# A change to a kernel

A Trainium2 kernel in Tile for eight cores. Each change is traced through the code before it is run; then its result is given, and at the end why.

## The inputs

From the reference program:

~~~python
D_MODEL = 1024
BATCH = 1
SEQ = 1024
DEPTH = 2
MIX_W = 256
N_BRANCH = 4
GM_CHUNK = 128
GM_GROUPS = 4
GM_GD = MIX_W // GM_GROUPS
ATT_HEADS = 4
ATT_HD = MIX_W // ATT_HEADS
DIL_PATTERNS = ((128, 1), (512, 4), (2048, 16))
ATT_BLOCK = 64
REL_BUCKETS = 32
REL_MAX_DIST = 1024
ML_HEADS = 4
ML_HD = MIX_W // ML_HEADS
ML_CHUNK = 64
ML_CONV = 3
POOL_WINDOWS = (2, 4, 8, 16)
POOL_GD = MIX_W // len(POOL_WINDOWS)
N_EXPERTS = 16
EXPERT_FF = 1024
EC_FACTOR = 2
DEEPNORM_ALPHA = (2 * DEPTH) ** 0.25
DEEPNORM_BETA = (8 * DEPTH) ** -0.25
LN_EPS = 1e-5
IN_SIZES = (MIX_W, MIX_W,
            3 * MIX_W,
            4 * MIX_W,
            2 * ML_HEADS, 2 * ML_HEADS,
            MIX_W,
            N_BRANCH * D_MODEL)
N_IN = 10 * MIX_W + 4 * ML_HEADS + N_BRANCH * D_MODEL
kernel_name = 'hybrid_gated_mixers_ec_moe_encoder'
_first_inputs = setup_float32
_narrow_inputs = setup_float32
~~~

The reference program's inputs, by name, type and shape, before any split over the cores:

~~~text
x: bfloat16 [1, 1024, 1024]
w_in: bfloat16 [2, 1024, 6672]
b_in: bfloat16 [2, 6672]
gm_ln_g: bfloat16 [2, 256]
gm_ws: bfloat16 [2, 4, 128, 128]
gm_bs: bfloat16 [2, 4, 128]
rel_bias: bfloat16 [32, 4]
ml_conv: bfloat16 [2, 3, 512]
ml_fbias: bfloat16 [2, 2, 4]
ml_norm_g: bfloat16 [2, 256]
pool_w: bfloat16 [2, 4, 64, 64]
pool_scale: bfloat16 [2, 256]
w_branch: bfloat16 [2, 4, 256, 1024]
w_out: bfloat16 [2, 1024, 1024]
ln1_g: bfloat16 [2, 1024]
ln1_b: bfloat16 [2, 1024]
w_router: bfloat16 [2, 1024, 16]
w_e1: bfloat16 [2, 16, 1024, 1024]
w_e3: bfloat16 [2, 16, 1024, 1024]
w_e2: bfloat16 [2, 16, 1024, 1024]
ln2_g: bfloat16 [2, 1024]
ln2_b: bfloat16 [2, 1024]
~~~

## The kernel

This version passes the check below. Parts that the changes do not touch are left out, as marked.

~~~python
import contextlib
import math
import numpy as np
import concourse.bass as bass
from concourse import mybir
from concourse.bass import ds
DBG = None
bf = mybir.dt.bfloat16
f32 = mybir.dt.float32
i32 = mybir.dt.int32
A = mybir.AluOpType
F = mybir.ActivationFunctionType
AX = mybir.AxisListType
G8 = [list(range(8))]
# ... lines 15 to 25 left out
def _bucket_consts():
# ... lines 27 to 34 left out
    mult = (n <= 64).astype(np.float64) + ((d % 4 == 0) & (n <= 256)) + ((d % 16 == 0) & (n <= 1023))
# ... lines 36 to 38 left out
C_SF = 0
C_SB = 4
# ... lines 41 to 46 left out
NCC = 44
def _core_consts():
    cc = np.zeros((8, 128, NCC), np.float32)
    bm = np.zeros((8, 128, 4, 128), np.float32)
    bh = np.zeros((8, 16, 4, 128), np.float32)
    for c in range(8):
# ... lines 53 to 66 left out
        for R in range(8):
            cc[c, :, C_R + R] = 128.0 * R
        for g, w in enumerate((2, 4, 8, 16)):
            for tp in range(128):
                pos = c * 128 + tp
                lo, hi = max(pos - w // 2, 0), min(pos + w // 2, 1024)
                for t in range(lo, hi):
# ... lines 74 to 77 left out
                    elif loc < 0:
                        bh[c, loc + 8, g, tp] += v
                    else:
                        bh[c, 8 + loc - 128, g, tp] += v
                bm[c, tp, g, tp] -= 1.0
    return cc, bm, bh
def kernel(tc, ins, outs):
    nc = tc.nc
    V, S, T, P, SP = nc.vector, nc.scalar, nc.tensor, nc.gpsimd, nc.sync
    def npbf(a):
        import ml_dtypes
        return np.ascontiguousarray(a).astype(ml_dtypes.bfloat16)
    oh, lm = _bucket_consts()
# ... lines 91 to 112 stand in the diff
    ch = pid // 4
    def dbg(name, ap):
        if DBG is None or name not in DBG:
            return
        t = nc.dram_tensor("dbg_" + name, list(ap.shape), ap.dtype)
        P.dma_start(out=t[:], in_=ap)
    def after(inst, dep):
        if dep is not None:
            tc.add_manual_dep(inst.ins, dep.ins.name, mybir.DependencyInfo(mybir.DependencyClass.Sync, mybir.DependencyReason.DATA), reason="prefetch order")
        return inst
    es = contextlib.ExitStack()
    with es:
        cst = es.enter_context(tc.sbuf_pool(name="cst", bufs=1))
# ... lines 126 to 128 left out
        ex = es.enter_context(tc.sbuf_pool(name="ex", bufs=2))
        sm = es.enter_context(tc.sbuf_pool(name="sm", bufs=2))
        psw = es.enter_context(tc.psum_pool(name="psw", bufs=2))
        pss = es.enter_context(tc.psum_pool(name="pss", bufs=4))
        dr = es.enter_context(tc.tile_pool(name="dr", bufs=1, space=bass.MemoryType.DRAM))
        def pw(dt=f32, n=1024):
            return psw.tile([128, n], dt, name="pw")
# ... lines 136 to 142 stand in the diff
            SP.dma_start(out=xn[:, r0:r1, :], in_=ins["x"][0, r0 * 128:r1 * 128, :].rearrange("(r p) d -> p r d", p=128))
        br = cst.tile([128, 1232], bf, name="br")
        P.memset(br[:], 0.0)
        plw = cst.tile([128, 2, 128], bf, name="plw")
        P.memset(plw[:], 0.0)
        ones = cst.tile([128, 512], bf, name="ones")
        V.memset(ones[:], 1.0)
        ifz = cst.tile([128, 2, 2, 16], f32, name="ifz")
        P.memset(ifz[:], 0.0)
        sh = cst.tile([1, 2, 8], f32, name="sh")
        P.memset(sh[:], 0.0)
        msk = cst.tile([1, 2, 8], f32, name="msk")
# ... lines 155 to 174 left out
        def load_bias_nat(l, Q):
# ... lines 176 to 181 left out
            Q.dma_start(out=fb[:], in_=ins["ml_fbias"][l].rearrange("a b -> (a b)").unsqueeze(0))
            P.tensor_tensor(br[0:1, 1224:1232], br[0:1, 1224:1232], fb[:], A.add)
        def load_bias_cols(l, Q):
            bi = ins["b_in"][l]
            bv = bi[512:2304].rearrange("(i c) -> c i", c=256)
            bc = wp.tile([128, 6], bf, name="bc")
            Q.dma_start(out=bc[0:64, 0:2], in_=bv[ds(hd * 64, 64), 0:2], allow_slow_non_contiguous=True)
            Q.dma_start(out=bc[64:128, 0:2], in_=bv[ds(hd * 64, 64), 3:5], allow_slow_non_contiguous=True)
            Q.dma_start(out=bc[:, 2:6], in_=bi[ds(pid * 512 + 2576, 512)].rearrange("(c p) -> p c", p=128), allow_slow_non_contiguous=True)
            bcf = wp.tile([128, 6], f32, name="bcf")
            P.tensor_copy(bcf[:, 0:2], bc[:, 0:2])
            P.tensor_scalar(bcf[:, 2:6], bc[:, 2:6], 0.5, None, A.mult)
# ... lines 194 to 205 stand in the diff
            Q.dma_start(out=gbs[:], in_=ins["gm_bs"][l].rearrange("g p -> p g"), allow_slow_non_contiguous=True)
            glg = wp.tile([128, 256], bf, name="glg")
            Q.dma_start(out=glg[:], in_=ins["gm_ln_g"][l].partition_broadcast(128))
            mng = wp.tile([128, 64], bf, name="mng")
            Q.dma_start(out=mng[:], in_=ins["ml_norm_g"][l, ds(hd * 64, 64)].partition_broadcast(128))
            for b in range(2):
                o = b * 64
                Q.dma_start(out=plw[o:o + 64, :, o:o + 64], in_=ins["pool_w"][l].rearrange("(a b) p q -> b p a q", b=2)[b])
            pls = wp.tile([128, 2], bf, name="pls")
            Q.dma_start(out=pls[:], in_=ins["pool_scale"][l].rearrange("(a p) -> p a", p=128), allow_slow_non_contiguous=True)
            plsf = wp.tile([128, 2], f32, name="plsf")
# ... lines 217 to 223 stand in the diff
            for j, n in enumerate(("ln%d_g" % i, "ln%d_b" % i)):
                after(SP.dma_start(out=t[:, j, :], in_=ins[n][l].partition_broadcast(128)), dep)
            return t
        def load_wad(l):
            t = we.tile([128, 8, 1024], bf, name="wbig")
            SP.dma_start(out=t[:, :, 0:512], in_=wi_of(l)[:, :, 0:512])
            SP.dma_start(out=t[:, :, 512:768], in_=wi_of(l)[:, :, 2320:2576])
            return t
        def load_wg(l, t):
            SP.dma_start(out=t[:, :, 464:976], in_=wi_of(l)[:, :, ds(pid * 512 + 2576, 512)])
        def load_wbr(l, dep=None):
            t = we.tile([128, 8, 1024], bf, name="wbig")
            wb = ins["w_branch"][l]
            after(SP.dma_start(out=t[:, 0:2, :], in_=wb[0].rearrange("(a p) d -> p a d", p=128)), dep)
            after(SP.dma_start(out=t[0:64, 2:6, :], in_=wb[1].rearrange("(a p) d -> p a d", p=64)), dep)
            after(SP.dma_start(out=t[64:128, 2:6, :], in_=wb[2].rearrange("(a p) d -> p a d", p=64)), dep)
            after(SP.dma_start(out=t[:, 6:8, :], in_=wb[3].rearrange("(a p) d -> p a d", p=128)), dep)
            return t
        def load_big(src, dep=None):
            t = we.tile([128, 8, 1024], bf, name="wbig")
            src = src.rearrange("(k p) d -> p k d", p=128)
            for z in range(4):
# ... lines 246 to 295 stand in the diff
            W["wo"] = load_big(ins["w_out"][0])
            W["e", 0, 1] = load_big(ins["w_e1"][0, 0])
        def rstd_of(mv, n, eps=EPS):
            r = sm.tile([128, n], f32, name="rstd")
            V.tensor_scalar(r[:], mv, eps, None, A.add)
            P.tensor_tensor(r[:], r[:], mhalf[:].to_broadcast([128, n]), A.pow)
            return r
        def residual_ln(z_src, g, b, outb, scale=1.0):
            st = sm.tile([128, 2, 6], f32, name="st")
            for z in range(2):
                zs = slice(z * 512, (z + 1) * 512)
                V.scalar_tensor_tensor(xres[:, zs], xres[:, zs], ALPHA * scale, z_src[z], A.mult, A.add)
# ... lines 308 to 311 left out
            for z in range(2):
                zs = slice(z * 512, (z + 1) * 512)
                V.scalar_tensor_tensor(xres[:, zs], xres[:, zs], mv[:, 0:1], g[:, zs], A.subtract, A.mult)
            for z in range(2):
                zs = slice(z * 512, (z + 1) * 512)
                V.scalar_tensor_tensor(outb[:, zs], xres[:, zs], r[:, 0:1], b[:, zs], A.mult, A.add)
            def finish():
                V.scalar_tensor_tensor(xres[:], xres[:], r[:, 0:1], b, A.mult, A.add)
            return finish
        def transpose_block(src, dst):
            pt = p1((128, 8, 128), bf)
            for k in range(8):
# ... lines 324 to 329 stand in the diff
            xo = act.tile([128, 8, 128], bf, name="xo")
            xT = act.tile([128, 8, 8, 128], bf, name="xT")
            if l == 0:
                for R in range(8):
                    pt = p1((128, 8, 128), bf)
                    for k in range(8):
                        T.transpose(pt[:, k, :], xn[:, R, k * 128:(k + 1) * 128], ident)
                    if R % 2:
                        S.copy(xT[:, R, :, :], pt[:])
                    else:
                        V.tensor_copy(xT[:, R, :, :], pt[:])
                V.tensor_copy(xo[:], xT[:, ds(pid, 1), :, :].rearrange("p a k t -> p (a k) t"))
            else:
                transpose_block(xb, xo)
                with tc.collective(replica_groups=G8, shared_outs=[xT[:]], sems=1) as cc_:
                    inc = cc_.remote_dma_broadcast_einops(
                        xT[:].rearrange("p r k t -> p r (k t)"), xo[:].rearrange("p k t -> p (k t)"),
                        remote_sem=cc_.sems[0], repeat="R p f -> S p R f")
                    cc_.wait_inc(cc_.sems[0], inc, acquire=[xT[:]])
# ... lines 349 to 371 left out
                V.scalar_tensor_tensor(at[:, 0:256], av[:, 256:512], mv[:, 0:1], W["glg"][:], A.subtract, A.mult)
# ... lines 373 to 381 left out
                    V.scalar_tensor_tensor(ya[:, sl], pm[:, sl], W["gbs"][:, g:g + 1], av[:, sl], A.add, A.mult)
# ... lines 383 to 388 left out
            def branch_d():
# ... lines 390 to 394 left out
                pd = p1((128, 2, 256))
# ... lines 396 to 413 left out
                S.copy(po[0:64, :, :], pp[0:64, :, :])
                S.copy(po[64:128, :, :], pp2[64:128, :, :])
                yield
                pm = p1((128, 2, 128))
                for j in range(2):
                    T.matmul(pm[:, j, :], plw[:, j, :], po[:, j, :], start=True, stop=True)
                for j in range(2):
                    S.mul(yT[:, 2 + j, :], pm[:, j, :], W["pls"][:, j:j + 1])
                yield
            ba = branch_a()
            bd = branch_d()
# ... lines 425 to 432 stand in the diff
                pn = p1((128, 2, 256))
                for z in range(2):
                    R = bp * 2 + z
                    for k in range(8):
                        T.matmul(pn[:, z, 0:208], xT[:, R, k, :], W["wm"][:, k, 256:464], start=(k == 0), stop=False)
                    first_mm = T.matmul(pn[:, z, 0:208], ones[:, 0:128], br[:, 1024:1232], start=False, stop=True)
                V.tensor_copy(ifn[:, bp * 2:bp * 2 + 2, :], pn[:, :, 192:208])
                rp = (fh * 4 + bp * 2) if bp < 2 else (bp * 2 - fh * 4)
                V.tensor_copy(v2[:, ds(rp, 2), :, 0:64], pn[:, :, 0:128].rearrange("p a (b c) -> p a b c", b=2))
                S.activation(oth[:, bp * 2:bp * 2 + 2, :], pn[:, :, 128:192], F.Tanh, scale=0.5)
# ... lines 443 to 447 left out
            acol = act.tile([128, 12], f32, name="acol")
            flo = act.tile([128, 2, 4], f32, name="flo")
            nMb = act.tile([128, 2, 512], f32, name="nMb", tag="C4")
            def chain():
# ... lines 452 to 501 left out
                V.tensor_scalar(acol[:], pcol[:, 0:12], -1.0, None, A.mult)
                S.activation(flo[:].rearrange("p a b -> p (a b)"), pcol[:, 12:20], F.Exp)
                for d_ in range(2):
                    pb2 = p1()
                    gx, c0 = ((gst, C_SF), (gsr, C_SB))[d_]
                    for i in range(4):
                        T.matmul(pb2[:, i * 128:(i + 1) * 128], ccs[0:16, c0 + i:c0 + i + 1].to_broadcast([16, 128]), gx[:, 1, :], start=True, stop=True)
                    S.copy(nMb[:, d_, :], pb2[:])
# ... lines 510 to 530 stand in the diff
                    V.tensor_scalar(dg[64:128, j * 3 + t_, :], ident[64:128, 64:128], W["cw"][64:128, j, t_:t_ + 1], None, A.mult)
            cth = act.tile([128, 1024], bf, name="cth", tag="F2")
            def proj(j):
                pq = pw()
# ... lines 535 to 546 stand in the diff
                    for t_ in range(3):
                        T.matmul(pc[64:128, z * 512:(z + 1) * 512], dg[64:128, j * 3 + t_, :], craw[64:128, j, z * 512 + t_:z * 512 + t_ + 512], start=(t_ == 0), stop=(t_ == 2))
                S.activation(cth[64:128, :], pc[64:128, :], F.Tanh, scale=0.5)
                own, othr = ds(fh * 512, 512), ds(512 - fh * 512, 512)
                if j == 0:
                    V.scalar_tensor_tensor(qBC[64:128, :], cth[64:128, own], 1.0, pc[64:128, own], A.add, A.mult)
                else:
                    V.scalar_tensor_tensor(kBC[64:128, 0:512], cth[64:128, own], 1.0, pc[64:128, own], A.add, A.mult)
                    V.scalar_tensor_tensor(kBC[64:128, 512:1024], cth[64:128, othr], 1.0, pc[64:128, othr], A.add, A.mult)
            ybc = act.tile([128, 4, 128], bf, name="ybc")
            pes, pTs = {}, {}
            def b_logits(i):
                ps = pw()
# ... lines 560 to 568 left out
            def b_trans(i):
                pt = p1((128, 8, 128), bf)
                for k in range(8):
                    T.transpose(pt[:, k, :], pes[i][:, k * 128:(k + 1) * 128], exch)
                pT = sm.tile([128, 8, 128], bf, name="pT")
                V.tensor_copy(pT[:, 0:4, :], pt[:, 0:4, :])
                S.copy(pT[:, 4:8, :], pt[:, 4:8, :])
                pTs[i] = pT
            def b_pv(i):
                for k in range(8):
# ... lines 579 to 641 stand in the diff
                    olo, ohi = (j + 1, 4) if d_ == 0 else (0, j)
# ... lines 643 to 665 stand in the diff
            V.reciprocal(den[:], den[:])
            hs = act.tile([128, 2, 4, 64], f32, name="hs", tag="D4")
            V.tensor_tensor(hs[:], cF[:, :, :, 0:64], den[:].unsqueeze(3).to_broadcast([128, 2, 4, 64]), A.mult)
            V.tensor_tensor(hs[:, 0], hs[:, 0], hs[:, 1], A.add)
            hst = sm.tile([128, 4, 6], f32, name="hst")
            hmv = sm.tile([128, 4, 2], f32, name="hmv")
            for i in range(4):
# ... lines 673 to 679 stand in the diff
            for i in range(4):
                V.tensor_scalar(hs[:, 0, i, :], hs[:, 0, i, :], hmv[:, i, 0:1], r[:, i:i + 1], A.subtract, A.mult)
            V.tensor_tensor(ybc[:, :, 64:128], hs[:, 0], og[:], A.mult)
            dbg("ybc%d" % l, ybc[:])
            pt = p1((128, 4, 128), bf)
            for i in range(4):
                T.transpose(pt[:, i, :], ybc[:, i, :], ident)
            ys = act.tile([128, 8, 128], bf, name="ys", tag="K2")
            V.tensor_copy(ys[:, 0:4, :], pt[:])
            S.copy(ys[:, 4:8, :], pt[:])
            yr = act.tile([128, 8, 128], bf, name="yr", tag="J2")
# ... lines 691 to 718 stand in the diff
            ylc = V.tensor_copy(yl[:], yr[:].rearrange("p (h f) t -> p h f t", f=2)[:, :, ds(ch, 1), :].rearrange("p h f t -> p h (f t)"))
            W["e", 0, 2] = load_big(ins["w_e2"][l, 0], ylc)
            mT = act.tile([128, 8, 128], bf, name="mT", tag="kBC")
            mTf = mT[:].rearrange("p k t -> p (k t)")
            po_ = [p1(), p1()]
            for z in range(2):
                zs = slice(z * 512, (z + 1) * 512)
                merge(1, z)
                V.tensor_tensor(gp[:, 0, zs], gp[:, 0, zs], gp[:, 1, zs], A.add)
                merge(2, z)
# ... lines 729 to 736 stand in the diff
            transpose_block(x1b, x1T)
            pl = p1((128, 16))
            for k in range(8):
                T.matmul(pl[:], x1T[:, k, :], W["wr"][:, k, :], start=(k == 0), stop=(k == 7))
            nmx = sm.tile([128, 1], f32, name="nmx")
            V.tensor_reduce(nmx[:], pl[:], AX.X, A.max, negate=True)
            aff = sm.tile([128, 16], f32, name="aff")
            ssum = sm.tile([128, 1], f32, name="ssum")
            S.activation(aff[:], pl[:], F.Exp, bias=nmx[:, 0:1], accum_out=ssum[:])
            V.reciprocal(ssum[:], ssum[:])
            V.tensor_scalar(aff[:], aff[:], ssum[:, 0:1], 1e-30, A.mult, A.max)
# ... lines 748 to 761 left out
            with tc.collective(replica_groups=G8, shared_outs=[kall[:]], sems=1) as cc_:
                inc = cc_.remote_dma_broadcast_einops(kall[:], kT[:], remote_sem=cc_.sems[0], repeat="R p f -> S p R f")
                cc_.wait_inc(cc_.sems[0], inc, acquire=[kall[:]])
            xa = act.tile([128, 8, 1024], bf, name="xT")
            with tc.collective(replica_groups=G8, shared_outs=[xa[:]], sems=1) as cc_:
                inc = cc_.remote_dma_broadcast_einops(xa[:], x1b[:], remote_sem=cc_.sems[0], repeat="R p f -> S p R f")
                cc_.wait_inc(cc_.sems[0], inc, acquire=[xa[:]])
# ... lines 769 to 771 left out
            for z in (1, 0):
                for j in range(2):
                    T.matmul(pkb[j][:, z * 512:(z + 1) * 512], selb[:, j:j + 1].to_broadcast([48, 128]), kall[:, z * 4:(z + 1) * 4, :], start=True, stop=True)
                if z:
                    pkc = p1((128, 8, 2))
                    for R in range(8):
                        T.matmul(pkc[:, R, :], kall[:, R, :], selb[:], start=True, stop=True)
            kc = act.tile([128, 8, 2], f32, name="kc")
            V.tensor_copy(kc[:], pkc[:])
            nkc = act.tile([128, 8, 2], f32, name="nkc")
            V.tensor_scalar(nkc[:], kc[:], -1.0, None, A.mult)
            khl = act.tile([128, 8, 2, 2], bf, name="khl")
            P.tensor_copy(khl[:, :, :, 0], kc[:])
            P.tensor_tensor(khl[:, :, :, 1], kc[:], khl[:, :, :, 0], A.subtract)
# ... lines 786 to 791 stand in the diff
                for j in range(2):
                    cmp = sm.tile([128, 1024], bf, name="cmp", tag=("pe", "pT")[j])
                    if j == 0:
# ... lines 795 to 800 stand in the diff
            V.tensor_copy(rk[:, 0:1, :], rsum[:, :, 0:1].rearrange("p j r -> p r j"))
            V.tensor_tensor(rk[:, 1:8, :], rsum[:, :, 1:8].rearrange("p j r -> p r j"), pcs[:, :, 1:8].rearrange("p j r -> p r j"), A.subtract)
            V.tensor_tensor(rk[:, :, 0], rk[:, :, 0], ccs[:, C_R:C_R + 8], A.add)
            V.tensor_scalar(rk[:, :, 1], rk[:, :, 1], 0.5, 511.5, A.mult, A.add)
            dbg("rk%d" % l, rk[:])
            rkb = act.tile([128, 8, 2], bf, name="rkb")
            V.tensor_copy(rkb[:], rk[:])
            Pm = act.tile([128, 8, 2, 128], bf, name="Pm", tag="B4")
            PT = act.tile([128, 2, 8, 128], bf, name="PT", tag="C4")
# ... lines 810 to 816 stand in the diff
            for kk in range(4):
                if kk % 2:
                    V.tensor_copy(xs[:, kk * 2:kk * 2 + 2, :], pg[kk][:])
                else:
                    S.copy(xs[:, kk * 2:kk * 2 + 2, :], pg[kk][:])
            pgs = psw.tile([128, 2, 2], f32, name="pw")
            for j in range(2):
                for R in range(8):
                    T.matmul(pgs[:, j, :], Pm[:, R, j, :], khl[:, R, j, :], start=(R == 0), stop=(R == 7))
            gts = act.tile([128, 2], f32, name="gts")
            V.tensor_reduce(gts[:], pgs[:], AX.X, A.add)
            for j in range(2):
                pt = psw.tile([128, 8, 128], bf, name="pw")
# ... lines 830 to 862 left out
            crb = [ex.tile([128, 8, 512], bf, name="ex"), ex.tile([128, 2, 8, 256], bf, name="ex")]
            pieces = ((0, 512), (512, 256), (768, 256))
            for c0, w in pieces:
                cs = csb[:, c0 * 8:(c0 + w) * 8].rearrange("p (r d) -> p r d", r=8)
                for R in range(8):
                    pc = p1()
                    for e in range(2):
                        T.matmul(pc[:, 0:w], PT[:, e, R, :], ye[:, e, c0:c0 + w], start=(e == 0), stop=(e == 1))
                    (V.tensor_copy if R % 2 else S.copy)(cs[:, R, :], pc[:, 0:w])
                cr = crb[0][:] if c0 == 0 else crb[1][:, (c0 - 512) // 256, :, :]
                with tc.collective(replica_groups=G8, shared_outs=[cr], sems=1) as cc_:
# ... lines 874 to 879 stand in the diff
                for R in range(8):
                    T.matmul(pf[c0 // 512][:, o:o + w], ident, cr[:, R, :], start=(R == 0), stop=(R == 7))
            xb = act.tile([128, 1024], bf, name="xb")
            ln2_finish = residual_ln([pf[0][:], pf[1][:]], lnp2[:, 0, :], lnp2[:, 1, :], xb)
            if l + 1 < L:
# ... lines 885 to 890 stand in the diff
                load_wg(l + 1, W["wm"])
                W["wad"] = load_wad(l + 1)
        xa = act.tile([128, 8, 1024], bf, name="xT")
        with tc.collective(replica_groups=G8, shared_outs=[xa[:]], sems=1) as cc_:
            inc = cc_.remote_dma_broadcast_einops(xa[:], xb[:], remote_sem=cc_.sems[0], repeat="R p f -> S p R f")
            cc_.wait_inc(cc_.sems[0], inc, acquire=[xa[:]])
        SP.dma_start(out=outs[0][0].rearrange("(r p) d -> p r d", p=128), in_=xa[:])
def _hankel_ap(src):
    return bass.AP(src.tensor, src.offset, [[1, 128], [1, 896]])
~~~

## The check

Each version is built for the chip and then run in the instruction-level simulator with its race detector on. The run must end, and the outputs must be finite and agree with the reference within bounds. A version can fail by a data race, a semaphore race, a deadlock, NaN or inf, wrong values, a read of memory that it has not written, or a refusal by the build. The simulator fills memory that was never written with NaN and refuses most reads of bytes that still belong to an earlier tile. Tile gives a tile its slot at its first write; tiles of one tag take their slots in the order in which the code first writes them, while other ready work may be reordered; a deadlock over slots is found when the kernel is built.

## Change 1, to the kernel above

~~~diff
--- before.py
+++ after.py
@@ -91,22 +91,21 @@
     cc, bm, bh = _core_consts()
     oh_d = nc.inline_tensor(npbf(oh), name="c_oh")
     lm_d = nc.inline_tensor(lm, name="c_lm")
-    cc_d = nc.inline_tensor(cc, name="c_cc")
-    bm_d = nc.inline_tensor(npbf(bm.reshape(8, 128, 512)), name="c_bm")
-    bh_d = nc.inline_tensor(npbf(bh.reshape(8, 16, 512)), name="c_bh")
     eye = np.eye(128, dtype=np.float32)
     idb_d = nc.inline_tensor(npbf(np.concatenate([eye, eye[::-1]], 1)), name="c_idb")
     ti = np.zeros((8, 128, 2), np.int32)
     ti[:, :, 0] = -1024
     ti[:, :, 1] = 1023 - np.arange(1024).reshape(8, 128)
-    ti_d = nc.inline_tensor(ti, name="c_ti")
-    idf_d = nc.inline_tensor(np.concatenate([eye, eye[::-1]], 1), name="c_idf")
-    iot = np.tile(np.arange(128, dtype=np.float32)[None, :], (128, 1))
-    iot_d = nc.inline_tensor(npbf(iot), name="c_iot")
     q = np.arange(128)
     trif = np.where(q[:, None] <= q[None, :], 0.0, -1e30).astype(np.float32)
     trib = np.where(q[:, None] >= q[None, :], 0.0, -1e30).astype(np.float32)
-    tri_d = nc.inline_tensor(np.concatenate([trif, trib], 1), name="c_tri")
+    shared = np.concatenate([eye, eye[::-1], trif, trib], 1)
+    blob_f = np.concatenate([np.broadcast_to(shared, (8, 128, 512)).view(np.int32), np.ascontiguousarray(cc).view(np.int32), ti], 2)
+    bf_d = nc.inline_tensor(np.ascontiguousarray(blob_f).view(np.float32), name="c_blobf")
+    iot = np.broadcast_to(np.arange(128, dtype=np.float32), (8, 128, 128))
+    bhp = np.zeros((8, 128, 512), np.float32)
+    bhp[:, 0:16] = bh.reshape(8, 16, 512)
+    bb_d = nc.inline_tensor(npbf(np.concatenate([iot, bm.reshape(8, 128, 512), bhp], 2)), name="c_blobb")
     pid = nc.partition_id()
     fh = pid % 2
     hd = pid // 2
@@ -136,7 +135,7 @@
         def p1(shape=(128, 512), dt=f32):
             return pss.tile(list(shape), dt, name="p1")
         idb = cst.tile([128, 256], bf, name="idb")
-        S.dma_start(out=idb[:], in_=idb_d[:])
+        SP.dma_start(out=idb[:], in_=idb_d[:])
         ident, exch = idb[:, 0:128], idb[:, 128:256]
         xn = we.tile([128, 8, 1024], bf, name="wbig")
         for r0, r1 in ((0, 1), (1, 2), (2, 4), (4, 6), (6, 8)):
@@ -194,12 +193,14 @@
             Q.dma_start(out=br[0:1, 0:512], in_=ins["b_in"][l:l + 1, 0:512])
             Q.dma_start(out=br[0:1, 512:768], in_=ins["b_in"][l:l + 1, 2320:2576])
             return bcf
-        def load_small(l, Q):
-            w = {}
+        def load_cw(l, Q):
             cw = wp.tile([128, 2, 3], bf, name="cw")
             cv_src = ins["ml_conv"][l].rearrange("t (i c) -> c i t", i=2)
             for i_ in range(2):
                 Q.dma_start(out=cw[64:128, i_, :], in_=cv_src[ds(hd * 64, 64), i_, :], allow_slow_non_contiguous=True)
+            return cw
+        def load_small(l, Q):
+            w = {}
             gws = wp.tile([128, 4, 128], bf, name="gws")
             Q.dma_start(out=gws[:], in_=ins["gm_ws"][l].rearrange("g p q -> p g q"))
             gbs = wp.tile([128, 4], bf, name="gbs")
@@ -217,7 +218,7 @@
             P.tensor_copy(plsf[:], pls[:])
             wr = wp.tile([128, 8, 16], bf, name="wr")
             Q.dma_start(out=wr[:], in_=ins["w_router"][l].rearrange("(k p) e -> p k e", p=128))
-            w.update(cw=cw, gws=gws, gbs=gbs, glg=glg, mng=mng, pls=plsf, wr=wr)
+            w.update(gws=gws, gbs=gbs, glg=glg, mng=mng, pls=plsf, wr=wr)
             return w
         def load_ln(l, i, dep=None):
             t = wp.tile([128, 2, 1024], bf, name="lnp")
@@ -246,50 +247,46 @@
                 after(SP.dma_start(out=t[:, z * 2:z * 2 + 2, :], in_=src[:, z * 2:z * 2 + 2, :]), dep)
             return t
         W = {}
+        oht = ex.tile([32, 2048], bf, name="ex")
+        SP.dma_start(out=oht[:], in_=oh_d[:])
+        rbt = act.tile([32, 1], bf, name="rbt")
+        SP.dma_start(out=rbt[:], in_=ins["rel_bias"][:, ds(hd, 1)], allow_slow_non_contiguous=True)
+        lmt = ex.tile([1, 2048], f32, name="ex")
+        SP.dma_start(out=lmt[:], in_=lm_d[:])
         W["wm"] = load_wm_nat(0)
         load_bias_nat(0, SP)
+        blobf = cst.tile([128, 514 + NCC], f32, name="blobf")
+        SP.dma_start(out=blobf[:], in_=bf_d[ds(pid, 1)].rearrange("a p n -> p (a n)"))
+        idn, exf, tri, ccs = blobf[:, 0:128], blobf[:, 128:256], blobf[:, 256:512], blobf[:, 512:512 + NCC]
+        tis = blobf[:, 512 + NCC:514 + NCC].bitcast(i32)
         load_wm_qk(0, W["wm"])
-        idf = cst.tile([128, 256], f32, name="idf")
-        P.dma_start(out=idf[:], in_=idf_d[:])
-        idn, exf = idf[:, 0:128], idf[:, 128:256]
-        ccs = cst.tile([128, NCC], f32, name="ccs")
-        P.dma_start(out=ccs[:], in_=cc_d[ds(pid, 1)].rearrange("a p n -> p (a n)"))
-        W["bcf"] = load_bias_cols(0, P)
-        oht = ex.tile([32, 2048], bf, name="ex")
-        P.dma_start(out=oht[:], in_=oh_d[:])
-        rbt = act.tile([32, 1], bf, name="rbt")
-        P.dma_start(out=rbt[:], in_=ins["rel_bias"][:, ds(hd, 1)], allow_slow_non_contiguous=True)
-        lmt = ex.tile([1, 2048], f32, name="ex")
-        P.dma_start(out=lmt[:], in_=lm_d[:])
-        W.update(load_small(0, P))
-        tis = cst.tile([128, 2], i32, name="tis")
-        P.dma_start(out=tis[:], in_=ti_d[ds(pid, 1)].rearrange("a p n -> p (a n)"))
+        W["bcf"] = load_bias_cols(0, SP)
+        W["cw"] = load_cw(0, SP)
+        load_wg(0, W["wm"])
+        blobb = cst.tile([128, 1152], bf, name="blobb")
+        SP.dma_start(out=blobb[:], in_=bb_d[ds(pid, 1)].rearrange("a p n -> p (a n)"))
+        iota = blobb[:, 0:128]
+        bms = blobb[:, 128:640].rearrange("p (g n) -> p g n", g=4)
+        bhs = blobb[0:16, 640:1152].rearrange("p (g n) -> p g n", g=4)
+        W["wad"] = load_wad(0)
+        W.update(load_small(0, SP))
         tab = dr.tile([1, 2560], f32, name="tab")
         U = cst.tile([128, 2, 896], f32, name="U")
-        def load_table():
+        def table_mm():
             for half in range(2):
                 pt = pw()
                 for z in range(2):
                     T.matmul(pt[0:1, z * 512:(z + 1) * 512], rbt[:], oht[:, half * 1024 + z * 512:half * 1024 + (z + 1) * 512], start=True, stop=True)
                 V.tensor_tensor(lmt[:, half * 1024:(half + 1) * 1024], lmt[:, half * 1024:(half + 1) * 1024], pt[0:1, :], A.add)
+        def load_table():
             SP.dma_start(out=tab[:, 256:256 + 2048], in_=lmt[:])
             o0 = 256 + 1023 - 511
             SP.dma_start(out=U[:, 0, :], in_=_hankel_ap(tab[0:1, o0:o0 + 896]))
             SP.dma_start(out=U[:, 1, :], in_=_hankel_ap(tab[0:1, ds(o0 + 512 - fh * 1024, 896)]))
-        load_wg(0, W["wm"])
-        tri = cst.tile([128, 256], f32, name="tri")
-        P.dma_start(out=tri[:], in_=tri_d[:])
-        iota = cst.tile([128, 128], bf, name="iota")
-        P.dma_start(out=iota[:], in_=iot_d[:])
-        bms = cst.tile([128, 4, 128], bf, name="bms")
-        P.dma_start(out=bms[:], in_=bm_d[ds(pid, 1)].rearrange("a p (g n) -> p (a g) n", g=4))
-        bhs = cst.tile([16, 4, 128], bf, name="bhs")
-        P.dma_start(out=bhs[:], in_=bh_d[ds(pid, 1)].rearrange("a p (g n) -> p (a g) n", g=4))
         selb = cst.tile([48, 2], bf, name="selb")
         V.tensor_copy(selb[:], ccs[0:48, C_SELE:C_SELE + 2])
         xb = act.tile([128, 1024], bf, name="xb")
         def load_rest():
-            W["wad"] = load_wad(0)
             SP.dma_start(out=xb[:], in_=ins["x"][0, ds(pid * 128, 128), :])
             W["lnp"] = load_ln(0, 1)
             W["wbr"] = load_wbr(0)
@@ -324,6 +321,10 @@
                 T.transpose(pt[:, k, :], src[:, k * 128:(k + 1) * 128], ident)
             V.tensor_copy(dst[:, 0:4, :], pt[:, 0:4, :])
             S.copy(dst[:, 4:8, :], pt[:, 4:8, :])
+        def warm(n):
+            pd = p1()
+            for i in range(n):
+                T.matmul(pd[:], ident, ones[:], start=(i == 0), stop=(i == n - 1))
         xres = act.tile([128, 1024], f32, name="xres")
         k0, k1 = math.sqrt(2.0 / math.pi), 0.044715
         for l in range(L):
@@ -425,8 +426,9 @@
             if l > 0:
                 for _ in ba:
                     pass
+                warm(6)
             v2 = act.tile([128, 8, 2, 65], bf, name="v2")
-            P.memset(v2[:, :, :, 64:65], 1.0)
+            V.memset(v2[:, :, :, 64:65], 1.0)
             oth = act.tile([128, 8, 64], bf, name="oth")
             ifn = act.tile([128, 8, 16], f32, name="ifn")
             for bp in range(4):
@@ -510,21 +512,30 @@
                 dbg("nMb%d" % l, nMb[:])
                 dbg("acol%d" % l, acol[:])
                 yield
-            gt = ex.tile([128, 8, 4, 128], bf, name="ex")
+            gt = ex.tile([128, 2, 8, 2, 128], bf, name="ex")
+            grc = ex.tile([128, 2, 8, 2, 128], bf, name="ex")
             def gates():
                 for cb in range(4):
                     for z in range(2):
                         pg = p1()
                         for k in range(8):
                             T.matmul(pg[:], W["wm"][:, k, 464 + cb * 128:464 + (cb + 1) * 128], xT[:, z * 4:(z + 1) * 4, k, :], start=(k == 0), stop=(k == 7))
-                        S.activation(gt[:, z * 4:(z + 1) * 4, cb, :], pg[:].rearrange("p (r t) -> p r t", t=128), F.Tanh, scale=0.5, bias=W["bcf"][:, 2 + cb:3 + cb])
+                            if k == 3:
+                                yield
+                        S.activation(gt[:, cb // 2, z * 4:(z + 1) * 4, cb % 2, :], pg[:].rearrange("p (r t) -> p r t", t=128), F.Tanh, scale=0.5, bias=W["bcf"][:, 2 + cb:3 + cb])
                         yield
+            def send_gates(h):
+                g_in = gt[:, h].rearrange("p r c t -> p r (c t)")
+                g_out = grc[:, h].rearrange("p r c t -> p r (c t)")
+                with tc.collective(replica_groups=G8, shared_outs=[grc[:, h]], sems=1) as cc_:
+                    inc = cc_.remote_dma_broadcast_einops(g_out, g_in, remote_sem=cc_.sems[0], rearrange="R p S f -> S p R f")
+                    cc_.wait_inc(cc_.sems[0], inc, acquire=[grc[:, h]])
             qBC = act.tile([128, 512], bf, name="qBC")
             kBC = act.tile([128, 1024], bf, name="kBC")
             qB, kB = qBC[0:64, :], kBC[0:64, :]
             craw = act.tile([128, 2, 1026], bf, name="craw", tag="B4")
-            P.memset(craw[64:128, :, 0:1], 0.0)
-            P.memset(craw[64:128, :, 1025:1026], 0.0)
+            V.memset(craw[64:128, :, 0:1], 0.0)
+            V.memset(craw[64:128, :, 1025:1026], 0.0)
             dg = act.tile([128, 6, 64], bf, name="dg")
             for j in range(2):
                 for t_ in range(3):
@@ -535,12 +546,17 @@
                 for z in range(2):
                     for k in range(8):
                         T.matmul(pq[:, z * 512:(z + 1) * 512], W["wm"][:, k, j * 128:(j + 1) * 128], xT[:, z * 4:(z + 1) * 4, k, :], start=(k == 0), stop=(k == 7))
-                S.activation(craw[64:128, j, 1:1025], pq[64:128, :], F.Identity, bias=W["bcf"][64:128, j:j + 1])
+                        if k == 3:
+                            yield
+                    S.activation(craw[64:128, j, 1 + z * 512:513 + z * 512], pq[64:128, z * 512:(z + 1) * 512], F.Identity, bias=W["bcf"][64:128, j:j + 1])
+                    if z == 0:
+                        yield
                 if j == 0:
                     V.tensor_scalar(qB.rearrange("p (i t) -> p i t", t=128)[:, :, ::-1], pq[0:64, ds(fh * 512, 512)].rearrange("p (i t) -> p i t", t=128), W["bcf"][0:64, 0:1], 0.125, A.add, A.mult)
                 else:
-                    V.tensor_scalar(kB[:, 0:512], pq[0:64, ds(fh * 512, 512)], W["bcf"][0:64, 1:2], None, A.add)
+                    S.activation(kB[:, 0:512], pq[0:64, ds(fh * 512, 512)], F.Identity, bias=W["bcf"][0:64, 1:2])
                     V.tensor_scalar(kB[:, 512:1024], pq[0:64, ds(512 - fh * 512, 512)], W["bcf"][0:64, 1:2], None, A.add)
+                yield
             def conv(j):
                 pc = pw()
                 for z in range(2):
@@ -579,63 +595,78 @@
                     T.matmul(pv[:, i, :], pTs[i][:, k, :], v2[:, k, 0, :], start=(k == 0), stop=(k == 7))
             gg = gates()
             cg = chain()
+            def g(n):
+                for _ in range(n):
+                    next(gg)
+            pv = None
+            p0, p1g = proj(0), proj(1)
             next(cg)
-            proj(0)
-            next(cg)
-            proj(1)
             if l == 0:
+                table_mm()
                 load_table()
                 load_rest()
-            next(cg)
+            for _ in p0:
+                pass
+            for _ in range(4):
+                next(cg)
+                next(p1g)
             conv(0)
-            next(cg)
+            g(1)
             conv(1)
             next(cg)
-            next(gg)
             b_logits(0)
-            next(cg)
+            g(2)
             b_logits(1)
             b_trans(0)
-            next(gg)
+            if l == 0:
+                next(ba)
+            g(1)
             pv = p1((128, 4, 65))
             b_pv(0)
             b_logits(2)
             b_trans(1)
-            next(gg)
+            next(bd)
+            g(1)
             b_pv(1)
             b_logits(3)
             b_trans(2)
+            next(ba, None)
+            g(1)
             b_pv(2)
             b_trans(3)
-            next(gg)
+            next(bd)
+            g(2)
             b_pv(3)
+            send_gates(0)
+            W["e", 0, 3] = load_big(ins["w_e3"][l, 0])
             rc = sm.tile([128, 4], f32, name="rc")
             V.reciprocal(rc[:], pv[:, :, 64])
             V.tensor_tensor(ybc[:, :, 0:64], pv[:, :, 0:64], rc[:].unsqueeze(2).to_broadcast([128, 4, 64]), A.mult)
             dgm = act.tile([128, 2, 4, 128], f32, name="dgm", tag="A4")
-            P.tensor_tensor(dgm[:], nMb[:].rearrange("p d (j t) -> p d j t", j=4), tri[:].rearrange("p (d t) -> p d t", d=2).unsqueeze(2).to_broadcast([128, 2, 4, 128]), A.add)
+            P.tensor_tensor(dgm[:], nMb[:].rearrange("p d (j t) -> p d j t", j=4), tri.rearrange("p (d t) -> p d t", d=2).unsqueeze(2).to_broadcast([128, 2, 4, 128]), A.add)
             P.tensor_tensor(dgm[:], dgm[:], acol[:, 0:8].rearrange("p (d j) -> p d j", d=2).unsqueeze(3).to_broadcast([128, 2, 4, 128]), A.add)
             wdg = act.tile([128, 2, 4, 128], bf, name="wdg", tag="J2")
             S.activation(wdg[:], dgm[:], F.Exp)
             pX = p1((128, 4, 65))
-            pO = [p1((128, 4, 65)), p1((128, 4, 65))]
             cF = act.tile([128, 2, 4, 65], f32, name="cF", tag="K2")
-            for j in range(4):
+            pss_ = {}
+            pO = []
+            def c_scores(u):
                 ps = pw()
-                T.matmul(ps[:, 0:512], kBC[64:128, 512 + j * 128:512 + (j + 1) * 128], qBC[64:128, :], start=True, stop=True)
-                wt = sm.tile([128, 4, 128], bf, name="wt")
-                S.activation(wt[:], nMb[:, ds(1 - fh, 1), :].rearrange("p o (a b) -> p (o a) b", b=128), F.Exp, bias=acol[:, 8 + j:9 + j])
-                sT = sm.tile([128, 4, 128], bf, name="sT")
-                V.scalar_tensor_tensor(sT[:], ps[:, 0:512].rearrange("p (a b) -> p a b", b=128), 1.0 / 32, wt[:], A.mult, A.mult)
-                for i in range(4):
-                    T.matmul(pX[:, i, :], sT[:, i, :], v2[:, 4 + j, 1, :], start=(j == 0 and i == 0), stop=(j == 3 and i == 3))
-                if j % 2:
-                    next(gg)
-            cX = act.tile([128, 4, 65], f32, name="cX")
-            S.copy(cX[:], pX[:])
-            for j in range(4):
-                ps = pw()
-                T.matmul(ps[:, 0:512], kBC[64:128, j * 128:(j + 1) * 128], qBC[64:128, :], start=True, stop=True)
+                c0 = 512 + u * 128 if u < 4 else (u - 4) * 128
+                T.matmul(ps[:, 0:512], kBC[64:128, c0:c0 + 128], qBC[64:128, :], start=True, stop=True)
+                pss_[u] = ps
+            def c_apply(u):
+                ps = pss_[u]
+                if u < 4:
+                    wt = sm.tile([128, 4, 128], bf, name="wt")
+                    S.activation(wt[:], nMb[:, ds(1 - fh, 1), :].rearrange("p o (a b) -> p (o a) b", b=128), F.Exp, bias=acol[:, 8 + u:9 + u])
+                    sT = sm.tile([128, 4, 128], bf, name="sT")
+                    V.scalar_tensor_tensor(sT[:], ps[:, 0:512].rearrange("p (a b) -> p a b", b=128), 1.0 / 32, wt[:], A.mult, A.mult)
+                    for i in range(4):
+                        T.matmul(pX[:, i, :], sT[:, i, :], v2[:, 4 + u, 1, :], start=(u == 0 and i == 0), stop=(u == 3 and i == 3))
+                    return
+                j = u - 4
                 for d_ in range(2):
                     lo, hi = (j, 4) if d_ == 0 else (0, j + 1)
                     wt = sm.tile([128, 4, 128], bf, name="wt")
@@ -643,23 +674,33 @@
                     if ohi > olo:
                         S.activation(wt[:, olo:ohi, :], nMb[:, d_, olo * 128:ohi * 128].rearrange("p (a b) -> p a b", b=128), F.Exp, bias=acol[:, d_ * 4 + j:d_ * 4 + j + 1])
                     sT = sm.tile([128, 4, 128], bf, name="sT")
+                    V.scalar_tensor_tensor(sT[:, j, :], ps[:, j * 128:(j + 1) * 128], 1.0 / 32, wdg[:, d_, j, :], A.mult, A.mult)
                     if ohi > olo:
                         V.scalar_tensor_tensor(sT[:, olo:ohi, :], ps[:, olo * 128:ohi * 128].rearrange("p (a b) -> p a b", b=128), 1.0 / 32, wt[:, olo:ohi, :], A.mult, A.mult)
-                    V.scalar_tensor_tensor(sT[:, j, :], ps[:, j * 128:(j + 1) * 128], 1.0 / 32, wdg[:, d_, j, :], A.mult, A.mult)
                     for i in range(lo, hi):
                         T.matmul(pO[d_][:, i, :], sT[:, i, :], v2[:, j, 1, :], start=(j == 0 and i == 0), stop=(j == 3 and i == 3))
-                if j % 2:
-                    next(gg)
-            grc = ex.tile([128, 8, 4, 128], bf, name="ex")
-            with tc.collective(replica_groups=G8, shared_outs=[grc[:]], sems=1) as cc_:
-                inc = cc_.remote_dma_broadcast_einops(grc[:].rearrange("p r c t -> p r (c t)"), gt[:].rearrange("p r c t -> p r (c t)"), remote_sem=cc_.sems[0], rearrange="R p S f -> S p R f")
-                cc_.wait_inc(cc_.sems[0], inc, acquire=[grc[:]])
-            W["e", 0, 3] = load_big(ins["w_e3"][l, 0])
+            c_scores(0)
+            for u in range(8):
+                if u < 7:
+                    c_scores(u + 1)
+                if u in (0, 1, 2, 4):
+                    g(1)
+                if u == 2:
+                    next(ba, None)
+                if u == 4:
+                    next(bd)
+                    cX = act.tile([128, 4, 65], f32, name="cX")
+                    S.copy(cX[:], pX[:])
+                    pO = [p1((128, 4, 65)), p1((128, 4, 65))]
+                c_apply(u)
             for d_ in range(2):
                 V.scalar_tensor_tensor(cF[:, d_, :, :], cX[:], ccs[:, C_F + d_:C_F + d_ + 1], pO[d_][:], A.mult, A.add)
+            g(4)
+            send_gates(1)
             for _ in ba:
                 pass
-            next(bd)
+            for _ in bd:
+                pass
             den = sm.tile([128, 2, 4], f32, name="den")
             V.scalar_tensor_tensor(den[:], cF[:, :, :, 64], -1.0, cF[:, :, :, 64], A.mult, A.max)
             V.tensor_tensor(den[:], den[:], flo[:], A.max)
@@ -673,7 +714,6 @@
                 V.bn_stats(hst[:, i, :], hs[:, 0, i, :])
                 V.bn_aggr(hmv[:, i, :], hst[:, i, :])
             r = rstd_of(hmv[:, :, 1], 4)
-            next(bd)
             og = act.tile([128, 4, 64], f32, name="og", tag="L2")
             P.tensor_scalar(og[:], oth[:, ds(fh * 4, 4), :], 0.5, 0.5, A.mult, A.add)
             P.tensor_tensor(og[:], og[:], W["mng"][:].unsqueeze(1).to_broadcast([128, 4, 64]), A.mult)
@@ -691,28 +731,28 @@
             with tc.collective(replica_groups=G8, shared_outs=[yr[:]], sems=1) as cc_:
                 inc = cc_.remote_dma_broadcast_einops(yr[:], ys[:], remote_sem=cc_.sems[0], rearrange="R p S f -> S p R f")
                 cc_.wait_inc(cc_.sems[0], inc, acquire=[yr[:]])
-            for _ in bd:
-                pass
             dbg("yT%d" % l, yT[:])
             gp = ex.tile([128, 4, 1024], bf, name="ex")
             wbr = W["wbr"]
-            def merge(n, z):
+            def merge(n, h):
                 pj = p1((128, 4, 128))
                 for kk in range(4):
-                    cs_ = slice((z * 4 + kk) * 128, (z * 4 + kk + 1) * 128)
+                    c0 = ((kk // 2) * 4 + 2 * h + kk % 2) * 128
+                    cs_ = slice(c0, c0 + 128)
                     if n in (0, 3):
                         o, w0 = (0, 0) if n == 0 else (2, 6)
                         for k in range(2):
                             T.matmul(pj[:, kk, :], wbr[:, w0 + k, cs_], yT[:, o + k, :], start=(k == 0), stop=(k == 1))
                     else:
-                        p0 = (n - 1) * 64
+                        q0 = (n - 1) * 64
                         for k in range(4):
-                            T.matmul(pj[:, kk, :], wbr[p0:p0 + 64, 2 + k, cs_], yl[p0:p0 + 64, k, :], start=(k == 0), stop=(k == 3))
-                V.scalar_tensor_tensor(gp[:, n, z * 512:(z + 1) * 512].rearrange("p (c t) -> p c t", t=128), grc[:, n * 2 + z, :, :], 1.0, pj[:], A.add, A.mult)
-            for n in (0, 3):
-                for z in range(2):
-                    merge(n, z)
-            V.tensor_tensor(gp[:, 0, :], gp[:, 0, :], gp[:, 3, :], A.add)
+                            T.matmul(pj[:, kk, :], wbr[q0:q0 + 64, 2 + k, cs_], yl[q0:q0 + 64, k, :], start=(k == 0), stop=(k == 3))
+                V.scalar_tensor_tensor(gp[:, n, h * 512:(h + 1) * 512].rearrange("p (a c t) -> p a c t", a=2, t=128), grc[:, h, n * 2:n * 2 + 2, :, :], 1.0, pj[:].rearrange("p (a c) t -> p a c t", a=2), A.add, A.mult)
+            for h in range(2):
+                hs_ = slice(h * 512, (h + 1) * 512)
+                merge(0, h)
+                merge(3, h)
+                V.tensor_tensor(gp[:, 0, hs_], gp[:, 0, hs_], gp[:, 3, hs_], A.add)
             if l == 0:
                 V.tensor_copy(xres[:], xb[:])
             yl = act.tile([128, 4, 128], bf, name="yl", tag="A4")
@@ -729,8 +769,9 @@
                 V.tensor_tensor(mTf[:, zs], gp[:, 0, zs], gp[:, 2, zs], A.add)
             for z in range(2):
                 for y in range(2):
-                    for k in range(z * 4, z * 4 + 4):
-                        T.matmul(po_[y][:], mT[:, k, :], W["wo"][:, k, y * 512:(y + 1) * 512], start=(k == 0), stop=(k == 7))
+                    for k in range(4):
+                        kd = (k // 2) * 4 + 2 * z + k % 2
+                        T.matmul(po_[y][:], mT[:, z * 4 + k, :], W["wo"][:, kd, y * 512:(y + 1) * 512], start=(z == 0 and k == 0), stop=(z == 1 and k == 3))
             x1b = act.tile([128, 1024], bf, name="x1b", tag="G2")
             ln1_finish = residual_ln([po_[0][:], po_[1][:]], W["lnp"][:, 0, :], W["lnp"][:, 1, :], x1b, 2.0)
             x1T = act.tile([128, 8, 128], bf, name="x1T", tag="F2")
@@ -786,6 +827,7 @@
             rk = act.tile([128, 8, 2], f32, name="rk")
             rsum = act.tile([128, 2, 8], f32, name="rsum")
             pcs = p1((128, 2, 8))
+            pdm = p1()
             first = True
             for R in range(7, -1, -1):
                 lo = R * 128
@@ -795,6 +837,9 @@
                         V.tensor_scalar(cmp[:, lo:], pkb[0][:, lo:], kc[:, R, 0:1], None, A.is_gt, A.add, accum_out=rsum[:, 0, R:R + 1])
                     else:
                         S.activation(cmp[:, lo:], pkb[1][:, lo:], F.Sign, bias=nkc[:, R, 1:2], accum_out=rsum[:, 1, R:R + 1])
+                    if j == 1 and 0 < R < 6:
+                        T.matmul(pdm[:], ident, ones[:], start=True, stop=True)
+                        T.matmul(pdm[:], ident, ones[:], start=True, stop=True)
                     for R2 in range(R + 1, 8):
                         T.matmul(pcs[:, j, R2:R2 + 1], cmp[:, R2 * 128:(R2 + 1) * 128], ones[:, 0:1], start=first, stop=(R == 0 and j == 1 and R2 == 7))
                         first = False
@@ -810,7 +855,7 @@
             xs = act.tile([128, 8, 256], bf, name="xs", tag="A4")
             pg = [p1((128, 2, 256)) for _ in range(4)]
             for R in range(8):
-                V.tensor_tensor(Pm[:, R, :, :], iota[:].unsqueeze(1).to_broadcast([128, 2, 128]), rkb[:, R, :].unsqueeze(2).to_broadcast([128, 2, 128]), A.is_equal)
+                V.tensor_tensor(Pm[:, R, :, :], iota.unsqueeze(1).to_broadcast([128, 2, 128]), rkb[:, R, :].unsqueeze(2).to_broadcast([128, 2, 128]), A.is_equal)
             for R in range(8):
                 for k in range(8):
                     gmm = T.matmul(pg[k // 2][:, k % 2, :], xa[:, R, k * 128:(k + 1) * 128], Pm[:, R, :, :], start=(R == 0 and k % 2 == 0), stop=(R == 7 and k % 2 == 1))
@@ -874,6 +919,7 @@
                     inc = cc_.remote_dma_broadcast_einops(cr, cs, remote_sem=cc_.sems[0], rearrange="R p S f -> S p R f")
                     cc_.wait_inc(cc_.sems[0], inc, acquire=[cr])
                 crs.append(cr)
+            warm(8)
             pf = [p1(), p1()]
             for (c0, w), cr in zip(pieces, crs):
                 o = c0 % 512
@@ -885,6 +931,7 @@
                 W = {}
                 load_bias_nat(l + 1, SP)
                 W["bcf"] = load_bias_cols(l + 1, SP)
+                W["cw"] = load_cw(l + 1, SP)
                 W.update(load_small(l + 1, SP))
                 W["wm"] = load_wm_nat(l + 1)
                 load_wm_qk(l + 1, W["wm"])
~~~

### Trace

1. The hunks in order.
   - Constants: `c_cc`, `c_idf`, `c_tri` and `c_ti` merge into `bf_d` [8,128,558]; `c_iot`, `c_bm` and `c_bh` merge into `bb_d` [8,128,1152].
   - `idb` loads on SP. `load_cw` is split from `load_small`.
   - Setup: P-issued loads become SP loads, `load_wad(0)` moves up, `table_mm` is split from `load_table`.
   - `warm(n)`: unread matmuls into a `p1` tile.
   - `v2` and `craw` memsets go to V.
   - `gt`, `grc` become [128,2,8,2,128], tag `ex`; `gates` yields twice per unit; `send_gates(h)` is new.
   - `proj` becomes a generator; `kB` first half goes to S.
   - Main schedule: interleaved `cg`, `p1g`, `gg`, `ba`, `bd`; scores pipelined over `psw`.
   - `merge(n, h)`, the `mT`/`wo` mapping, `pdm`, `warm(8)`, `W["cw"]` for the next layer.

2. Blob widths. `shared` is 4*128 = 512, `cc` is 44, `ti` is 2, total 558 = 514 + `NCC`. The slices 0:128, 128:256, 256:512, 512:556 and 556:558 match that order. The second blob is 128 + 512 + 512 = 1152, sliced the same way, with `bhs` on partitions 0:16 where `bhp[:, 0:16]` holds `bh`. In bytes, 558*4 = 2232 equals the old 1024 + 176 + 1024 + 8, and 2304 equals 256 + 1024 + 1024, so space does not grow. The names `ccs`, `tri`, `iota`, `bms`, `bhs` and `tis` stay bound before the printed uses.

3. Does the integer part survive as f32? `ti[:, :, 0] = -1024` is 0xFFFFFC00, a NaN pattern when seen as f32. The concatenation runs in int32, so the bits are kept. The load is f32 to f32, with no cast, so it is a plain copy allowed on SP (the Trainium skill's DMA page ties casts to GpSimd and allows plain copies on SP). `tis` reads it through `.bitcast(i32)`, and the other named slices exclude columns 556:558. No printed instruction computes on it as a float. Whether some check looks at the DMA's bytes as floats is not settled by the code; this stays a residual risk.

4. `ex` rotation, two slots. First writes: `oht`, `lmt`, `gt`, `grc`, `gp`, `crb[0]`, `crb[1]`. `gt` needs `oht` released: its last read is in `table_mm`, before the first `g(1)`. `grc` needs `lmt` released: its last read is the store to `tab`, before `send_gates(0)`. `gp` needs `gt` or `grc` free: `gt` is last read by `send_gates(1)`, before the merges. Size: 2*8*2*128 = 4096 bf16, as before.

5. Gate counts. Eight units, two yields each, give 16. Before `send_gates(0)` the calls are 1+2+1+1+1+2 = 8, which is units 0..3, cb 0 and 1, both z: exactly `gt[:, 0]`. In the u loop, u = 0, 1, 2, 4 give four, then `g(4)`: 16 in total, so cb 2 and 3 are complete before `send_gates(1)`. No `next` overruns. The second set of gates writes `gt[:, 1]` while half 0 is sent: disjoint bytes.

6. Other generators. `proj` yields at k = 3 of z = 0, after z = 0's activation, at k = 3 of z = 1, and at the end: 4. `p0` is drained; `p1g` gets four `next`s, whose last lies behind the `kB` writes. `craw` and `qB` are written before `conv` and `b_logits` read them. `cg` gets 1 + 4 + 1 = 6, the old number. `bd` gets three plain `next`s and a drain where it had two and a drain; two yields are printed at its end, and any further yield is in lines left out. `ba` uses `next(ba, None)` after one plain call at l == 0.

7. `psw`, two slots. `table_mm` finishes before `p0` runs. `p1g` holds one slot over three chain steps, leaving one. In the score loop, `c_scores(u + 1)` needs the slot of u − 1, whose last reader is in `c_apply(u - 1)`, already issued. At u = 0: `ps` 0 and 1 open; at u = 3: 3 and 4; at u = 7 none is added. Does `ba` or `bd` want a `psw` slot there? Those lines are left out; the printed `pd` and `pm` are `p1`.

8. `pss`, four slots. In the B phase `pv` is held. After the fifth `g`, `pg` is open too; `b_trans(2)` adds `pt`; a branch may hold one more: 4. `pt` is released by its two copies. In the C phase `pX` is open; `pg` is open from u = 0 to 1 and from 2 to 4; `cX` is copied before `pO`'s two tiles are first written, so `pX` can leave. `g(4)` follows the `cF` reads of `pO`. No printed point needs a fifth held tile.

9. `proj` reading `pq` half z = 0 while PE writes half z = 1: 512 f32 is one 2 KiB bank, so the halves are different banks. The Trainium skill's PSUM page puts the collision at bank and quadrant, which different banks avoid.

10. Merge layout. A sender r owns gate columns r*512, so r = n*2 + a and cb = 2h + c. The output chunk is a*4 + 2h + c. `c0 = ((kk // 2) * 4 + 2 * h + kk % 2) * 128` is that, for kk = 0, 1, 2, 3 at h = 1: chunks 2, 3, 6, 7. `grc[:, h, n*2:n*2+2]` is [128,2,2,128] in the same (a c t) order. `kd` for z = 1: k = 0..3 gives 2, 3, 6, 7, matching `mT[:, 4 + k]`. The additions use the same halves. Start falls at z = 0, k = 0 and stop at z = 1, k = 3 per bank.

11. The two collectives. Each has its own semaphore and its own half of `grc`; each waits for its own `inc` with `acquire` on that half. Merges read both halves after both waits.

12. Dummy matmuls. `pdm` is its own `p1` bank, start and stop on each; `pcs`'s `first` flag acts on another bank, so its bits stay. `pcs` is first written at R = 6, `pdm` at R = 5. `pkc` was copied before. `pg`'s four tiles come after the last `pdm` matmul and the `rk` read of `pcs`. `warm` reads `ident` and `ones`, both written.

13. Weight slots. `e3` moves before the second gates. If its slot came from `wm` or `wad`, the load would wait for PE work that needs nothing from `e3`, so no cycle forms. The `wbig` first-write order is otherwise kept. `W["cw"]` is set in both layers before `dg` reads it.

14. `kB` on S: PSUM in, SBUF bf16 out, a [64,1] f32 bias on partitions 0:64: legal. The removed P loads had no hand-written waits.

15. Weighing. No printed line gives a fault. The riskiest new access is the remote write into the split `grc`, closed by the separate `wait_inc(..., acquire=[grc[:, h]])` and the gate count of exactly 8 before half 0. The residue is the NaN-patterned integers in `blobf` and the hidden yields and tiles of `branch_a` and `branch_d`. The forecast is a pass.

Verdict before the run: it passes the check (chance of passing: 70 in 100).

### Result

The version produced NaN or inf.

~~~text
concourse.bass_interp.WorkerFailure: Worker process crashed during simulation: 1 (exit code 1), 2 (exit code 1), 3 (exit code 1), 4 (exit code 1), 5 (exit code 1), 6 (exit code 1), 7 (exit code 1), 8 (exit code 1)
Worker 1 raised bass_rust.NonfiniteError: c_blobf has 128 nan elements, 0.17921146953405018%
(The other workers' errors are in this exception's `raised`, and on stderr.)
~~~

## Trying a fix

Step 3 found this as its residual risk: `c_blobf` is read as f32, and `ti[:, :, 0] = -1024` gives 128 NaN patterns in 128*558 elements, the printed 0.179 percent. The blob must hold -1024.0; `tis` then needs a conversion to i32. `c_blobb` holds no integer bit patterns.

~~~diff
--- before.py
+++ after.py
@@ -101,6 +101,6 @@
     trib = np.where(q[:, None] >= q[None, :], 0.0, -1e30).astype(np.float32)
     shared = np.concatenate([eye, eye[::-1], trif, trib], 1)
-    blob_f = np.concatenate([np.broadcast_to(shared, (8, 128, 512)).view(np.int32), np.ascontiguousarray(cc).view(np.int32), ti], 2)
-    bf_d = nc.inline_tensor(np.ascontiguousarray(blob_f).view(np.float32), name="c_blobf")
+    blob_f = np.concatenate([np.broadcast_to(shared, (8, 128, 512)), cc, ti.astype(np.float32)], 2)
+    bf_d = nc.inline_tensor(np.ascontiguousarray(blob_f), name="c_blobf")
     iot = np.broadcast_to(np.arange(128, dtype=np.float32), (8, 128, 128))
     bhp = np.zeros((8, 128, 512), np.float32)
@@ -259,5 +259,6 @@
         SP.dma_start(out=blobf[:], in_=bf_d[ds(pid, 1)].rearrange("a p n -> p (a n)"))
         idn, exf, tri, ccs = blobf[:, 0:128], blobf[:, 128:256], blobf[:, 256:512], blobf[:, 512:512 + NCC]
-        tis = blobf[:, 512 + NCC:514 + NCC].bitcast(i32)
+        tis = cst.tile([128, 2], i32, name="tis")
+        V.tensor_copy(tis[:], blobf[:, 512 + NCC:514 + NCC])
         load_wm_qk(0, W["wm"])
         W["bcf"] = load_bias_cols(0, SP)
~~~

Every element of `c_blobf` is now a finite f32, and the integers from -1024 to 1023 convert exactly. `tis` is an i32 tile again, as before the change, so its left-out uses see the old form. It costs 8 data bytes per partition in `cst`, plus padding. The first load stopped the run, so the reordered schedule, the split gate exchange and the hidden branch yields passed the build but remain untested in the simulator; they are the main risk. Chance of passing: 80 in 100.

The patched version passed the check.

The patch removes exactly what the message reports: `c_blobf` now holds no NaN. By the code, `tis` receives the same integers as before, so the patch only quiets the simulator's check and mends nothing that a chip would be expected to meet; neither version was run on a chip. "The blob must hold -1024.0" is too strong: the integers could also have stayed in an int32 tensor of their own, as before the change. "The first load stopped the run" is wrong: the `oht`, `rbt` and `lmt` loads are issued before that of `blobf`. The merged load stays whole, for one more V copy and a small tile. The hidden yields passed only together with the other hunks.

## Why change 1 failed

The message reports 128 NaN elements in `c_blobf`, which are the 128 copies of -1024 in one core's slice, seen as f32. From this it is inferred that the simulator tests what a load reads in the dtype of the view through which it is read, here f32, so that a later `.bitcast(i32)` gives that load no exemption. Before the change the integers lay in `c_ti`, int32, and were loaded into an i32 tile.

Only the simulator's check objects. On a chip the load should do no harm: the Trainium skill's DMA page makes memcpy the default operation, and this f32-to-f32 transfer has no cast, so the bits should arrive unchanged (not run).

The trace in hindsight. Step 3 reached the place and went wrong in closing it. It wrote that -1024 is "a NaN pattern when seen as f32", then let the matter pass because "No printed instruction computes on it as a float" and left a possible check on the DMA's bytes as "a residual risk". It did not settle whether a plain copy is tested for NaN, and step 15 then forecast a pass over that open question. Step 15's "No printed line gives a fault" was false: the printed `.view(np.float32)` over `ti` makes the fault.

The printed code already held what mattered: the DRAM tensor is declared f32, `blobf` is an f32 tile, and the load covers all 558 columns. The stated check fails a version by NaN or inf. A certain NaN on every core and every schedule in an f32 operand belonged at the head of the ranking.

Recounting steps 2, 5, 6 and 12 gives the same numbers: 558 columns, 8 gate calls before `send_gates(0)`, 6 chain calls, `pcs` from R = 6. The patched version passed with those counts unchanged; the patch rewrote the line that builds `blob_f` but kept its width.

To carry over. When integer constants are packed into a float-typed tensor, work out each value's bit pattern as that float type: a small negative int32 such as -1024 is a NaN in f32, and the simulator can reject it where it is read through an f32 view, before any bitcast back.
